# A change to a kernel

A Trainium2 kernel in Tile. Each change is traced through the code before it is run; then its result is given, and at the end why.

## The inputs

From the reference program:

~~~python
D_MODEL = 1024
BATCH = 1
SEQ = 512
DEPTH = 1
CHUNK = 64
Q_BLOCK = 128
N_MEM = 256
EPS = 1e-6
SSD_HEADS = 16
SSD_HEAD_DIM = 64
SSD_D_INNER = SSD_HEADS * SSD_HEAD_DIM
SSD_GROUPS = 4
SSD_STATE = 128
SSD_CONV = 4
SSD_XBC = SSD_D_INNER + 2 * SSD_GROUPS * SSD_STATE
MLA_HEADS = 16
MLA_Q_RANK = 384
MLA_KV_RANK = 256
MLA_NOPE = 64
MLA_ROPE = 32
MLA_V = 64
ROPE_THETA = 10000.0
MIX_WIDTH = SSD_D_INNER + MLA_HEADS * MLA_V
IN_SSD = SSD_D_INNER + SSD_XBC + SSD_HEADS
IN_MLA = MLA_Q_RANK + MLA_KV_RANK + MLA_ROPE
IN_WIDTH = IN_SSD + IN_MLA
MEM_HEADS = 4
MEM_HEAD_DIM = D_MODEL // MEM_HEADS
D_FF = 2816
FFN_CONV = 3
kernel_name = "hybrid_ssd_mla_memory_convffn_block"
~~~

The reference program's inputs, by name, type and shape:

~~~text
x: float32 [1, 512, 1024]
mem: float32 [1, 256, 1024]
positions: int32 [1, 512]
norm_mix_w: float32 [1, 1024]
w_in: float32 [1, 1024, 3760]
ssd_conv_w: float32 [1, 4, 2048]
ssd_conv_b: float32 [1, 2048]
ssd_dt_bias: float32 [1, 16]
ssd_a_log: float32 [1, 16]
ssd_d: float32 [1, 16]
ssd_norm_w: float32 [1, 1024]
mla_q_norm_w: float32 [1, 384]
mla_w_q_up: float32 [1, 384, 1536]
mla_kv_norm_w: float32 [1, 256]
mla_w_kv_up: float32 [1, 256, 2048]
w_out: float32 [1, 2048, 1024]
norm_memx_w: float32 [1, 1024]
norm_mem_w: float32 [1, 1024]
w_mem_q: float32 [1, 1024, 1024]
w_mem_k: float32 [1, 1024, 1024]
w_mem_v: float32 [1, 1024, 1024]
w_mem_o: float32 [1, 1024, 1024]
norm_ffn_w: float32 [1, 1024]
w_ffn_up: float32 [1, 1024, 5632]
ffn_conv_w: float32 [1, 3, 5632]
ffn_conv_b: float32 [1, 5632]
w_ffn_down: float32 [1, 2816, 1024]
norm_final_w: float32 [1024]
~~~

## The kernel

This version passes the check below. Parts that the changes do not touch are left out, as marked.

~~~python
import numpy as np
import concourse.bass as bass
import concourse.tile as tile
from concourse import mybir
from concourse._compat import with_exitstack
F32 = mybir.dt.float32
F32R = mybir.dt.float32r
I32 = mybir.dt.int32
AF = mybir.ActivationFunctionType
ALU = mybir.AluOpType
AX = mybir.AxisListType
P = 128
T = 512
NT = T // P
D = 1024
KD = D // P
EPS = 1e-6
SSD_H, SSD_G, SSD_N = 16, 4, 128
HPG = SSD_H // SSD_G
GW = 256
MLA_H, QR, KVR, NOPE, ROPE, VD = 16, 384, 256, 64, 32, 64
QH = NOPE + ROPE
KROWS = QH + NT
C_X, C_B, C_C, C_DT = 1024, 2048, 2560, 3072
LATW = SSD_H + QR + KVR + ROPE
MEM_H, MEM_D, NMEM = 4, 256, 256
FF = 2816
FM = FF // P
MASK_NEG = -float(2 ** 100)
PLAN = ('z z z z d a l l b', 'l l d a i q0 k0 p1 q1 b p1 q2 k1 p1 q3 k2', 'p1 d a k3 p1 b p1', 'p1 d U p2 b p3 s S')
def shape_constants():
    t = np.arange(P)[:, None]
    l = np.arange(P)[None, :]
    cen = ((t > 63) & (t <= l)).astype(np.float32) - ((t > l) & (t <= 63))
    c = np.concatenate([t == l, t <= l, cen, t <= l, t > l, np.ones((P, P))], axis=1).astype(np.float32)
    m = np.zeros((NT, 2, T), np.float32)
    for j in range(NT):
        m[j, 0, j * P:j * P + 64] = 1.0
        m[j, 1, j * P + 64:(j + 1) * P] = MASK_NEG
    f = np.array([np.float32(1.0) / np.float32(np.float64(10000.0) ** np.float64(np.float32(i) / np.float32(ROPE)))
                  for i in range(0, ROPE, 2)], np.float32).reshape(1, ROPE // 2)
    return c, m, f
def two_pi_parts():
    rest, parts = 2.0 * np.pi, []
    for _ in range(3):
        e = int(np.floor(np.log2(rest))) - 11
        p = np.floor(rest / 2.0 ** e) * 2.0 ** e
        parts.append(float(p))
        rest -= p
    return parts
@with_exitstack
def tile_block(ctx, tc, x, mem, positions, norm_mix_w, w_in, ssd_conv_w, ssd_conv_b, ssd_dt_bias,
# ... lines 53 to 57 left out
    PS = bass.MemoryType.PSUM
    base = ctx.enter_context(tc.tile_pool(name="base", bufs=1))
    psum = ctx.enter_context(tc.tile_pool(name="psum", bufs=1, space=PS))
    dram = ctx.enter_context(tc.tile_pool(name="dram", bufs=1, space=bass.MemoryType.DRAM))
    def bank(tag, bufs):
        return psum.tile([P, 512], F32, name=tag, tag=tag, bufs=bufs)
    def acc_bank():
        return bank("acc", 3)
    def tr_bank():
        return bank("tr", 2)
    def s_bank():
        return bank("s", 2)
    def pv_bank():
        return bank("pv", 1)
    def f32(ap):
        return ap.bitcast(F32)
    def split(hi, lo, src, scale=None):
        if scale is None:
            first = nc.scalar.copy(hi, src)
            nc.vector.tensor_tensor(lo, src, f32(hi), ALU.subtract)
            return first.ins
        else:
            nc.scalar.activation(hi, src, AF.Copy, scale=scale)
            nc.vector.scalar_tensor_tensor(lo, src, scale, f32(hi), ALU.mult, ALU.subtract)
    def mm3(acc, lhs, rhs, first, last, more=False):
        (lh, ll), (rh, rl) = lhs, rhs
        nc.tensor.matmul(acc, lhsT=lh, rhs=rh, start=first, stop=False, skip_group_check=more)
        nc.tensor.matmul(acc, lhsT=lh, rhs=rl, start=False, stop=False, skip_group_check=more)
        nc.tensor.matmul(acc, lhsT=ll, rhs=rh, start=False, stop=last, skip_group_check=more)
    def tsl(t):
        return slice(t * P, (t + 1) * P)
    cst = base.tile([P, 2 * P], F32, name="cst")
    ident, tril = cst[:, 0:P], cst[:, P:2 * P]
    act_tiles = [base.tile([P, KD, T], F32R, name=f"A{i}", tag=f"A{i}", bufs=1) for i in "hl"]
    neg_half = base.tile([P, 1], F32, name="neg_half")
    nc.vector.memset(neg_half, -0.5)
    def transpose(dst, src):
        n = src.shape[0]
        nc.tensor.transpose(dst, src, ident[:n, :n])
    def row_tile(r, src):
        n = r.shape[-1]
        nc.sync.dma_start(r, src.broadcast_to([P, n]))
        return r
    def k4(shape, name, dt=F32):
        return base.tile(list(shape), dt, name=name, tag="k4", bufs=13)
    def k1(shape, name, dt=F32):
        return base.tile(list(shape), dt, name=name, tag="k1", bufs=8)
    def kx(shape, name, dt=F32):
        return base.tile(list(shape), dt, name=name, tag="kx", bufs=1)
    def small(shape, name, bufs=4, dt=F32):
        return base.tile(shape, dt, name=name, tag=name, bufs=bufs)
    def rstd_of(ss, n, tag=""):
        ms = small([P, 1], "ms" + tag, 2 if tag else 4)
        nc.vector.tensor_scalar(ms, ss, 1.0 / n, EPS, ALU.mult, ALU.add)
        rs = small([P, 1], "rs" + tag, 2 if tag else 4)
        nc.gpsimd.tensor_tensor(rs, ms, neg_half, ALU.pow)
        return rs
    def wload(src, a, b):
        raw = base.tile([P, a, b], F32, name="wr", tag="wr", bufs=3)
        nc.sync.dma_start(raw, src)
        return raw
    def wsplit(raw, halves=False):
        _, a, b = raw.shape
        hi = base.tile([P, a, b], F32R, name="wh", tag="wh", bufs=4)
        lo = base.tile([P, a, b], F32R, name="wl", tag="wl", bufs=4)
        if halves:
            nc.scalar.copy(hi, raw)
            nc.vector.tensor_tensor(lo[:, 0:a // 2], raw[:, 0:a // 2], f32(hi[:, 0:a // 2]), ALU.subtract)
            nc.gpsimd.tensor_tensor(lo[:, a // 2:], raw[:, a // 2:], f32(hi[:, a // 2:]), ALU.subtract)
        else:
            split(hi, lo, raw)
        return hi, lo
    def wpage(src, a, b):
        return wsplit(wload(src, a, b))
    def wcols(w, c0, n, k0=0):
        v = w[k0:k0 + D, c0:c0 + n].rearrange("(k p) c -> p k c", p=P)
        if n == P:
            hi, lo = wpage(v, KD, n)
            return [(hi[:, 4 * j:4 * j + 4], lo[:, 4 * j:4 * j + 4]) for j in range(2)]
        kn = 1024 // n
        return [wpage(v[:, kn * j:kn * j + kn], kn, n) for j in range(KD // kn)]
    def fm_pass(acc, pages, m, act, n0, n1):
        for k in range(KD):
            hi, lo = pages[k // 4]
            mm3(acc[:, n0:n1], (hi[:, k % 4, tsl(m)], lo[:, k % 4, tsl(m)]),
                (act[0][:, k, n0:n1], act[1][:, k, n0:n1]), k == 0, k == KD - 1)
    def gemm_fm(pages, m, act, n, evac):
        acc = acc_bank()[:, :n]
        fm_pass(acc, pages, m, act, 0, n)
        evac(acc)
    def gemm_tm(pages, t, act, n, evac, new=acc_bank, between=None):
        ah, al = act
        acc = new()[:, :n]
        for k in range(KD):
            if between and k == KD // 2:
                between()
            kn = KD // len(pages)
            hi, lo = pages[k // kn]
            mm3(acc, (ah[:, k, tsl(t)], al[:, k, tsl(t)]), (hi[:, k % kn], lo[:, k % kn]), k == 0, k == KD - 1)
        evac(acc)
    def sq_part(src, ss, junk, scale=1.0):
        nc.scalar.activation(junk, src, AF.Square, scale=scale, accum_out=ss)
    def ss_total(parts):
        ss = small([P, 1], "ss")
        nc.vector.tensor_reduce(ss, parts, axis=AX.X, op=ALU.add)
        return ss
    def norm_T(xn, src, wrow, hi, lo, t, ss=None, bank=tr_bank):
        if ss is None:
            ss = small([P, 1], "ss")
            nc.scalar.activation(xn, src, AF.Square, accum_out=ss)
        rs = rstd_of(ss, D)
        for j in range(2):
            h = slice(512 * j, 512 * (j + 1))
            nc.vector.scalar_tensor_tensor(xn[:, h], src[:, h], rs, wrow[:, h], ALU.mult, ALU.mult)
            ps = bank().rearrange("p (k t) -> p k t", k=4)
            for k in range(4):
                transpose(ps[:, k], xn[:, tsl(4 * j + k)])
            split(hi[:, 4 * j:4 * j + 4, tsl(t)], lo[:, 4 * j:4 * j + 4, tsl(t)], ps)
    def act_pair(tag, shape=(P, KD, T)):
        return [base.tile(list(shape), F32R, name=f"{tag}{i}", tag=f"{tag}{i}", bufs=1) for i in "hl"]
    def page(name):
        return base.tile([P, 2, T], F32R, name=name, tag="L", bufs=5)
    hT = act_tiles
    fcw = base.tile([P, 3, 2 * FM], F32, name="fcw")
    fcb = base.tile([P, 2 * FM], F32, name="fcb")
    scw = base.tile([P, 4, 16], F32, name="scw")
    cosb = base.tile([P, NT, ROPE], F32, name="cosb")
    sinb = base.tile([P, NT, ROPE], F32, name="sinb")
    dt = base.tile([P, NT, SSD_H], F32, name="dt")
    dec = base.tile([P, 3, NT, SSD_H], F32, name="dec")
    cenT = base.tile([P, NT, SSD_H], F32, name="cenT")
    acT = dram.tile([NT, SSD_H, P], F32, name="acT")
    memT_d = dram.tile([P, 2, KD, NMEM], F32, name="memT_d")
    x1_d = dram.tile([NT, P, D], F32, name="x1_d")
# ... lines 192 to 194 left out
    def lat_units(c0, n):
        box = {}
        def unit(t, between=None):
            gemm_tm(box["p"], t, hT, n, lambda a: nc.scalar.copy(lat[:, t, c0:c0 + n], a), between=between)
        return [lambda t=t, **kw: unit(t, **kw) for t in range(NT)], box
    lat0, lat0_box = lat_units(0, 256)
    nw = k4([1, D], "nw")
    nc.sync.dma_start(nw, norm_mix_w)
    xt = [k4([P, D], "x") for t in range(NT)]
    for h in range(2):
        nc.sync.dma_start(xt[0][:, 512 * h:512 * (h + 1)], x[0, tsl(0), 512 * h:512 * (h + 1)])
    nc.sync.dma_start(ident, consts[:, 0:P])
    raws = [wload(w_in[0][512 * j:512 * (j + 1), C_DT:C_DT + 256].rearrange("(k p) c -> p k c", p=P), 4, 256)
            for j in range(2)]
    for t in range(1, NT):
        nc.sync.dma_start(xt[t], x[0, tsl(t), :])
    nc.sync.dma_start(tril, consts[:, P:2 * P])
    ones = k1([1, P], "ones")
    nc.vector.memset(ones, 1.0)
    scb = base.tile([P, 16], F32, name="scb")
    drow = base.tile([P, SSD_H], F32, name="drow")
    wrow = []
    E_ = mybir.EngineType
    with tc.manual_schedule(engines={E_.PE, E_.Activation, E_.DVE}):
        spin = acc_bank()
        def keep_warm(n):
            for _ in range(n):
                nc.tensor.matmul(spin[:, 0:P], lhsT=ones, rhs=ones, start=True, stop=True)
# ... lines 223 to 231 left out
        nc.vector.scalar_tensor_tensor(ms0, sa, EPS, sb, ALU.add, ALU.add)
        nc.gpsimd.tensor_tensor(rs0, ms0, neg_half, ALU.pow)
        rstd = {0: rs0}
        ps_ = {}
        def sq(t):
            ss = small([P, 1], "ss")
            nc.scalar.activation(xns[t], xt[t], AF.Square, accum_out=ss)
            rstd[t] = rstd_of(ss, D)
        def tr(t):
            for j in range(2):
                h = slice(512 * j, 512 * (j + 1))
                nc.vector.scalar_tensor_tensor(xns[t][:, h], xt[t][:, h], rstd[t], wrow[j], ALU.mult, ALU.mult)
                ps = ps_[t, j] = (pv_bank() if (2 * t + j) % 3 == 2 else tr_bank()).rearrange("p (k t) -> p k t", k=4)
                for k in range(4):
                    transpose(ps[:, k], xns[t][:, tsl(4 * j + k)])
        def ev(t):
            for j in range(2):
                last = split(hT[0][:, 4 * j:4 * j + 4, tsl(t)], hT[1][:, 4 * j:4 * j + 4, tsl(t)], ps_[t, j])
            return last
# ... lines 251 to 260 left out
        def turn_next(t):
            tr(t)
            if t + 1 < NT and t > 1:
                sq(t + 1)
            return ev(t)
# ... lines 266 to 270 left out
    dcst = k4([P, 4 * P], "dcst")
    nc.sync.dma_start(dcst, consts[:, 2 * P:])
    nc.sync.dma_start(drow, ssd_d.broadcast_to([P, SSD_H]))
    W = NT * SSD_H
    dtw = k4([P, 16, 64], "dtw")
# ... lines 276 to 278 left out
    nc.scalar.activation(ea, alog, AF.Exp)
    nc.vector.tensor_scalar(ea, ea, -1.0, None, ALU.mult)
    dt_n = iter(range(1, 16))
    def dt_tile(name):
        return dtw[:, next(dt_n)].rearrange("p (t h) -> p t h", t=NT)
# ... lines 284 to 288 left out
    den = dt_tile("den")
    nc.vector.tensor_scalar(den, e, 2.0, None, ALU.add)
    nc.vector.reciprocal(den, den)
    sv = dt_tile("sv")
# ... lines 293 to 295 left out
    ser = dt_tile("ser")
    nc.vector.tensor_scalar(ser, s2, 1.0 / 19, None, ALU.mult)
    for i in range(17, 2, -2):
        nc.vector.scalar_tensor_tensor(ser, ser, 1.0 / i, s2, ALU.add, ALU.mult)
# ... lines 300 to 309 left out
    nc.vector.tensor_copy(act_, ps[0:W, 0:P])
    nc.sync.dma_start(acT.rearrange("t h l -> (t h) l"), act_)
    ps = s_bank()
    nc.tensor.matmul(ps[:, 0:W], lhsT=cen, rhs=adt2, start=True, stop=True)
# ... lines 314 to 318 left out
    cw = k4([16, 5, P], "cw")
    nc.sync.dma_start(cw[:, 0:4], ssd_conv_w[0].rearrange("k (m p) -> m k p", p=P))
    nc.sync.dma_start(cw[:, 4], ssd_conv_b[0].rearrange("(m p) -> m p", p=P))
    ps = tr_bank()
    for k in range(5):
        transpose(ps[:, k * 16:(k + 1) * 16], cw[:, k])
    nc.vector.tensor_scalar(scw.rearrange("p k m -> p (k m)"), ps[:, 0:64], 0.5, None, ALU.mult)
    nc.vector.tensor_scalar(scb, ps[:, 64:80], 0.5, None, ALU.mult)
    fw = k4([2 * FM, 4, P], "fw")
    nc.sync.dma_start(fw[:, 0:3], ffn_conv_w[0].rearrange("k (m p) -> m k p", p=P))
    nc.sync.dma_start(fw[:, 3], ffn_conv_b[0].rearrange("(m p) -> m p", p=P))
    ps = tr_bank()
    psv = ps[:, 0:4 * 2 * FM].rearrange("p (k m) -> p k m", k=4)
    for k in range(4):
        transpose(psv[:, k], fw[:, k])
    nc.vector.tensor_scalar(fcw[:, :, 0:FM], psv[:, 0:3, 0:FM], 0.5, None, ALU.mult)
    nc.vector.tensor_copy(fcw[:, :, FM:], psv[:, 0:3, FM:])
    nc.vector.tensor_scalar(fcb[:, 0:FM], psv[:, 3, 0:FM], 0.5, None, ALU.mult)
    nc.vector.tensor_copy(fcb[:, FM:], psv[:, 3, FM:])
    rot = k4([P, 6, 64], "rot")
    pi_ = rot[:, 5, 0:NT].bitcast(I32)
    nc.sync.dma_start(pi_, positions[0].rearrange("(t p) -> p t", p=P))
    pf = rot[:, 0, 0:NT]
    nc.vector.tensor_copy(pf, pi_)
# ... lines 343 to 347 left out
    nc.vector.tensor_scalar(kk, ang, float(1.0 / (2 * np.pi)), magic, ALU.mult, ALU.add)
    nc.vector.tensor_scalar(kk, kk, magic, None, ALU.subtract)
    khi = rot[:, 4].rearrange("p (t f) -> p t f", t=NT).bitcast(F32R)
    split(khi, klo, kk)
# ... lines 352 to 356 left out
    nc.vector.scalar_tensor_tensor(kk, ang, -1.0, ang, ALU.mult, ALU.min)
    nc.vector.tensor_scalar(kk, kk, float(np.pi / 2), None, ALU.add)
    nc.scalar.activation(sinb[:, :, H2:], ang, AF.Sin)
    nc.scalar.activation(cosb[:, :, 0:H2], kk, AF.Sin)
    nc.vector.tensor_copy(cosb[:, :, H2:], cosb[:, :, 0:H2])
    nc.vector.tensor_scalar(sinb[:, :, 0:H2], sinb[:, :, H2:], -1.0, None, ALU.mult)
    mrow = row_tile(k4([P, D], "mrow"), norm_mem_w)
    mT = base.tile([P, 2, KD, NMEM], F32R, name="mT", tag="Bh", bufs=1)
    for s in range(2):
        mr = k4([P, D], "mr")
        nc.sync.dma_start(mr, mem[0, tsl(s), :])
        norm_T(k4([P, D], "xn"), mr, mrow, mT[:, 0], mT[:, 1], s)
    nc.sync.dma_start(memT_d, f32(mT))
    yS = act_pair("B")
    def conv_silu(acc, m, i):
        cb_ = cu[i]
        u, th = cb_[:, 0], cb_[:, 1]
        nc.scalar.activation(u, acc, AF.Identity, scale=scw[:, 3, m:m + 1], bias=scb[:, m:m + 1])
        for s in (1, 2, 3):
            nc.vector.scalar_tensor_tensor(u[:, s:], acc[:, :T - s], scw[:, 3 - s, m:m + 1], u[:, s:],
                                           ALU.mult, ALU.add)
        nc.scalar.activation(th, u, AF.Tanh)
        nc.vector.scalar_tensor_tensor(th, th, 1.0, u, ALU.add, ALU.mult)
        return th
    def to_rows(src):
        ps = tr_bank().rearrange("p (t f) -> p t f", t=NT)
        for t in range(NT):
            transpose(ps[:, t], src[:, tsl(t)])
        return ps
    grp = [dict() for _ in range(SSD_G)]
    BC = {"B": [], "C": []}
    cu, Br, xrow, Ms, xss = [], [], [], [], []
    def new(lst, shape, name, dt=F32):
        lst.append(k4(shape, name, dt))
# ... lines 391 to 397 left out
    zrow = base.tile([P, NT, GW], F32, name="zrow", tag="L", bufs=5)
# ... lines 399 to 416 left out
    def bc_unit(g, which):
        st = grp[g]
        def evac(acc):
            v = conv_silu(acc, (8 if which == "B" else 12) + g, which == "C")
            st[which] = BC[which][g % 2]
            split(st[which][:, 0], st[which][:, 1], v)
            st["v"] = v
        gemm_fm(wcols(w_in[0], (C_B if which == "B" else C_C) + P * g, P), 0, hT, T, evac)
    def bc_rows(g, which):
        st = grp[g]
        if which == "B":
            st["Br"] = Br[g % 2]
            split(st["Br"][:, 0], st["Br"][:, 1], to_rows(st["v"]))
    def x_unit(g, j):
        st = grp[g]
        if j == 0:
            st["x"] = xrow[g % 2]
            st["xp"] = wcols(w_in[0], C_X + GW * g, GW)
        def evac(acc):
            st["v"] = conv_silu(acc, 2 * g + j, j)
        gemm_fm(st["xp"], j, hT, T, evac)
    def x_rows(g, j):
        nc.scalar.copy(grp[g]["x"][:, :, tsl(j)], to_rows(grp[g]["v"]))
    def z_unit(g, t):
        st = grp[g]
        if t == 0:
            st["z"] = zrow
            st["zp"] = wcols(w_in[0], GW * g, GW)
            st["gw"] = row_tile(gw[g % 2], ssd_norm_w[:, g * GW:(g + 1) * GW])
        def evac(acc):
            zt = st["z"][:, t]
            nc.scalar.activation(zt, acc, AF.Tanh, scale=0.5)
            nc.vector.scalar_tensor_tensor(zt, zt, 1.0, acc, ALU.add, ALU.mult)
        gemm_tm(st["zp"], t, hT, GW, evac)
    def xbc_units(g):
        return [(lambda w=w: bc_unit(g, w), lambda w=w: bc_rows(g, w)) for w in "BC"] + \
               [(lambda j=j: x_unit(g, j), lambda j=j: x_rows(g, j)) for j in range(2)]
    def bch(a, n=64):
        return a.unsqueeze(2).broadcast_to([P, HPG, n])
    def h3(a):
        return a.rearrange("p (h d) -> p h d", h=HPG)
    def ssd_a(g, c):
        st, hs = grp[g], slice(g * HPG, (g + 1) * HPG)
        B, C = st["B"], st["C"]
        b = (g * NT + c) % 2
        E = aE[:, b]
        nc.gpsimd.dma_start(E, acT[c, hs, :].unsqueeze(0).broadcast_to([P, HPG, P]))
        cb = s_bank()[:, 0:P]
        mm3(cb, (B[:, 0, tsl(c)], B[:, 1, tsl(c)]), (C[:, 0, tsl(c)], C[:, 1, tsl(c)]), True, True)
# ... lines 466 to 472 left out
        M = Ms[b]
        split(M[:, 0], M[:, 1], E)
        xr = h3(st["x"][:, c])
        nc.gpsimd.tensor_tensor(xd[:, 0], xr, bch(dt[:, c, hs]), ALU.mult)
        nc.gpsimd.tensor_tensor(xd[:, 1], xd[:, 0], bch(dec[:, 1, c, hs]), ALU.mult)
        xs = xss[b]
        split(xs[:, 0], xs[:, 1], xd.rearrange("p i h d -> p i (h d)"))
        xD = xDs[b]
        nc.gpsimd.tensor_tensor(xD, xr, bch(drow[:, hs]), ALU.mult)
        st[c] = (M, xs, xD)
    def ssd_b(g, c):
# ... lines 484 to 486 left out
        if c:
            yo = s_bank()[:, 0:GW]
            S = st["S"][1]
            mm3(yo, (C[:, 0, tsl(c)], C[:, 1, tsl(c)]), S, True, True)
            nc.vector.tensor_tensor(y1, h3(yo), bch(dec[:, 0, c, hs]), ALU.mult)
            nc.gpsimd.tensor_tensor(xD, xD, y1, ALU.add)
        if c < NT - 1:
            sn = s_bank()[:, 0:GW]
# ... lines 495 to 498 left out
            else:
                raw = st["S"][0]
                nc.gpsimd.tensor_tensor(h3(raw), h3(raw), bch(dec[:, 2, c, hs]), ALU.mult)
                nc.vector.tensor_tensor(raw, sn, raw, ALU.add)
            split(Shl[0], Shl[1], raw)
# ... lines 504 to 516 left out
        nc.scalar.activation(y, y, AF.Copy, scale=rs)
        nc.gpsimd.tensor_tensor(y, y, st["gw"], ALU.mult)
        st["y", c] = y
    def ssd_d(g, c):
        y = grp[g].pop(("y", c))
        ps = tr_bank()[:, 0:GW].rearrange("p (k t) -> p k t", k=2)
        for k in range(2):
            transpose(ps[:, k], y[:, tsl(k)])
        split(yS[0][:, 2 * g:2 * g + 2, tsl(c)], yS[1][:, 2 * g:2 * g + 2, tsl(c)], ps)
    LT = []
    def lat_init():
        LT.extend(k4([P, 2, T], "lt", F32R) for _ in range(3))
        LT.extend(page("lt") for _ in range(2))
        qkl = k4([P, 1024], "qkl")
        box["qw"], box["kvw"] = row_tile(qkl[:, 0:QR], mla_q_norm_w), row_tile(qkl[:, QR:QR + KVR], mla_kv_norm_w)
        box["ln"] = qkl[:, QR + KVR:]
        nc.vector.tensor_scalar(box["qw"], box["qw"], float(QH) ** -0.5, None, ALU.mult)
        x4 = k4([P, 4, 256], "xo")
        xo.extend(x4[:, i] for i in range(3))
        box["lnk"] = [gw[0], x4[:, 3]]
    def lat_norm(t, o, n, w, l0, l1, ln):
        ss = small([P, 1], "ssl", 2)
        src = lat[:, t, SSD_H + o:SSD_H + o + n]
        nc.scalar.activation(ln, src, AF.Square, accum_out=ss)
        rs = rstd_of(ss, n, "l")
        nc.vector.scalar_tensor_tensor(ln, src, rs, w, ALU.mult, ALU.mult)
        ps = tr_bank().rearrange("p (k t) -> p k t", k=4)
        for k in range(l0, l1):
            transpose(ps[:, k - l0], ln[:, tsl(k - l0)])
        for k in range(l0, l1):
            split(LT[k][:, 0, tsl(t)], LT[k][:, 1, tsl(t)], ps[:, k - l0])
    def lat_q(t):
        lat_norm(t, 0, QR, box["qw"], 0, 3, box["ln"])
    def lat_kv(t):
        lat_norm(t, QR, KVR, box["kvw"], 3, 5, box["lnk"][t % 2])
        kr = lat[:, t, SSD_H + QR + KVR:]
        tmp = small([P, ROPE], "krt", 1)
        nc.vector.tensor_tensor(tmp[:, 0:H2], kr[:, H2:], sinb[:, t, 0:H2], ALU.mult)
        nc.vector.tensor_tensor(tmp[:, H2:], kr[:, 0:H2], sinb[:, t, H2:], ALU.mult)
        nc.vector.tensor_tensor(kr, kr, cosb[:, t], ALU.mult)
        nc.vector.tensor_tensor(kr, kr, tmp, ALU.add)
    with tc.issue_after(last):
        for u, rows in xbc_units(0):
            u()
            rows()
    box = {}
    def out_part(half, i):
        j, t = divmod(i, NT)
        cc = slice(256 * j, 256 * (j + 1))
        if t == 0:
            v = w_out[0][512 * half:512 * (half + 1), cc].rearrange("(k p) c -> p k c", p=P)
            box["p"] = wpage(v, 4, 256)
        hi, lo = box["p"]
        xs_ = (xo1 if half else xo)[i % (4 if half else len(xo))]
        nc.sync.dma_start(xs_, x1_d[t, :, cc] if half else x[0, tsl(t), cc])
        acc = acc_bank()[:, 0:256]
        for k in range(4):
            kk = 4 * half + k
            mm3(acc, (yS[0][:, kk, tsl(t)], yS[1][:, kk, tsl(t)]), (hi[:, k], lo[:, k]), k == 0, k == 3)
        nc.vector.tensor_tensor(xs_, acc, xs_, ALU.add)
        nc.sync.dma_start(x1_d[t, :, cc], xs_)
    seq = [(g, c) for g in range(SSD_G) for c in range(NT)]
    late_pages = []
    def late_unit(t):
        n, c0 = LATW - 256, C_DT + 256
        if t == 0:
            late_pages.extend(wpage(w_in[0][2 * P * j:2 * P * (j + 1), c0:c0 + n].rearrange(
                "(k p) c -> p k c", p=P), 2, n) for j in range(4))
        acc = acc_bank()[:, :n]
        for k in range(KD):
            hi, lo = late_pages[k // 2]
            mm3(acc, (hT[0][:, k, tsl(t)], hT[1][:, k, tsl(t)]), (hi[:, k % 2], lo[:, k % 2]), k == 0, k == KD - 1)
        nc.scalar.copy(lat[:, t, 256:], acc)
    late = [lambda t=t: late_unit(t) for t in range(NT)]
    parts = [lambda i=i: out_part(0, i) for i in range(16)]
    ssd_a(0, 0)
    yM = act_pair("A")
    qrow = [k4([P, 2, 4, QH], "qrow") for _ in range(2)]
    kts, qts = [], []
    def setup_kq1():
        for b in range(2):
            kt = k4([P, 2, T], f"kt{b}", F32R)
            qt = k4([P, 2, T], f"qt{b}", F32R)
            for i, (tl, w) in enumerate(((qt, masks[:, 0]), (kt, masks[:, 1]))):
                nc.vector.memset(f32(tl[QH:KROWS, 1]), 0.0)
                nc.gpsimd.dma_start(tl[QH:KROWS, 0], w)
            kts.append(kt)
            qts.append(qt)
    def setup_kq2():
        ps = tr_bank()
        for t in range(NT):
            transpose(ps[0:QH, tsl(t)], lat[:, t, LATW - QH:])
        for kt in kts:
            split(kt[NOPE:QH, 0], kt[NOPE:QH, 1], ps[NOPE:QH])
    st = {}
    rts = [k1([P, 4, ROPE], "rt") for _ in range(2)]
    wkh, wkl = (page(n).rearrange("p i (n c) -> p i n c", n=2) for n in ("wkh", "wkl"))
    vs = [k4([P, 2, 2, 4, VD], "v", F32R) for _ in range(2)]
    pbs = [k4([P, 1024], "p") for _ in range(2)]
    p1s = [k1([P, 2 * P], "p1") for _ in range(2)]
    xo1 = [k1([P, 256], "xs_") for _ in range(4)]
    PT = kx([P, 2, 13, P], "PT", F32R)
    yt = base.tile([P, T], F32, name="yt", tag="L", bufs=5)
    def q_up(q4):
        wq = mla_w_q_up[0][:, q4 * 4 * QH:(q4 + 1) * 4 * QH].rearrange("(k p) c -> p k c", p=P)
        pa = wpage(wq[:, 0:2], 2, 4 * QH)
        pb = wpage(wq[:, 2:3], 1, 4 * QH)
        st["q"] = []
        for t in range(NT):
            acc = acc_bank()[:, 0:4 * QH]
            for k in range(3):
                hi, lo = (pa[0][:, k], pa[1][:, k]) if k < 2 else (pb[0][:, 0], pb[1][:, 0])
                mm3(acc, (LT[k][:, 0, tsl(t)], LT[k][:, 1, tsl(t)]), (hi, lo), k == 0, k == 2)
            r = qrow[t // 2][:, t % 2]
            nc.scalar.copy(r.rearrange("p h c -> p (h c)"), acc)
            tm = rts[t % 2]
            bc = lambda a: a.unsqueeze(1).broadcast_to([P, 4, a.shape[1]])
            nc.gpsimd.tensor_tensor(tm[:, :, 0:H2], r[:, :, NOPE + H2:], bc(sinb[:, t, 0:H2]), ALU.mult)
            nc.gpsimd.tensor_tensor(tm[:, :, H2:], r[:, :, NOPE:NOPE + H2], bc(sinb[:, t, H2:]), ALU.mult)
            nc.gpsimd.tensor_tensor(r[:, :, NOPE:], r[:, :, NOPE:], bc(cosb[:, t]), ALU.mult)
            nc.gpsimd.tensor_tensor(r[:, :, NOPE:], r[:, :, NOPE:], tm, ALU.add)
            st["q"].append(r)
    def kv_page(q4):
        wkv = mla_w_kv_up[0][:, q4 * 512:(q4 + 1) * 512].rearrange("(k p) c -> p k c", p=P)
        raw = base.tile([P, 2, 512], F32, name="wr", tag="wr", bufs=3)
        nc.sync.dma_start(raw, wkv)
        for k in range(2):
            pv4 = lambda tl: tl[:, k].rearrange("p n (h d) -> p h n d", h=4)
            split(pv4(wkh), pv4(wkl), raw[:, k].rearrange("p (h n d) -> p h n d", h=4, n=2))
    def v_up():
        kh, kl = wkh, wkl
        st["v"] = []
        for t in range(NT):
            acc = acc_bank()[:, 0:256]
            for k in range(2):
                mm3(acc, (LT[3 + k][:, 0, tsl(t)], LT[3 + k][:, 1, tsl(t)]), (kh[:, k, 1], kl[:, k, 1]),
                    k == 0, k == 1)
            v = vs[t // 2][:, t % 2]
            a4 = acc.rearrange("p (r e d) -> p r e d", r=2, e=2)
            nc.scalar.copy(v[:, :, 0::3], a4)
            nc.vector.tensor_tensor(v[:, :, 1:3], a4, f32(v[:, :, 0::3]), ALU.subtract)
            st["v"].append(v)
    def k_pair(pr):
        kh, kl = wkh, wkl
        acc = acc_bank()
        for k in range(2):
            mm3(acc, (kh[:, k, 0, tsl(pr)], kl[:, k, 0, tsl(pr)]), (LT[3 + k][:, 0], LT[3 + k][:, 1]), k == 0, k == 1)
        for e in range(2):
            split(kts[e][0:NOPE, 0], kts[e][0:NOPE, 1], acc[e * NOPE:(e + 1) * NOPE])
    def prep(h):
        if h % 4 == 0:
            kv_page(h // 4)
        if h % 2 == 0:
            k_pair(h % 4 // 2)
        ps = acc_bank()
        for t in range(NT):
            transpose(ps[0:QH, tsl(t)], st["q"][t][:, h % 4])
        split(qts[h % 2][0:QH, 0], qts[h % 2][0:QH, 1], ps[0:QH])
    POFF = (384, None, 0, 512)
    def scores(h, qi):
        q, k = qts[h % 2], kts[h % 2]
        n = P * (qi + 1)
        if qi:
            s = s_bank()[:, 0:n]
            mm3(s, (q[0:KROWS, 0, tsl(qi)], q[0:KROWS, 1, tsl(qi)]), (k[0:KROWS, 0, 0:n], k[0:KROWS, 1, 0:n]),
                True, True)
        else:
            ps = s_bank()[:, 0:2 * P].rearrange("p (i l) -> p i l", i=2)
            nc.tensor.matmul(ps, lhsT=q[0:KROWS, 0, tsl(0)], rhs=k[0:KROWS, :, 0:P], start=True, stop=False)
            nc.tensor.matmul(ps[:, 0], lhsT=q[0:KROWS, 1, tsl(0)], rhs=k[0:KROWS, 0, 0:P], start=False, stop=True)
            s = pbs[h % 2][:, POFF[0]:POFF[0] + n]
            nc.scalar.copy(s, ps[:, 1])
            nc.vector.tensor_tensor(s, ps[:, 0], s, ALU.add)
        nm = small([P, 1], "nm")
        nc.vector.tensor_reduce(nm, s, axis=AX.X, op=ALU.max, negate=True)
        p_ = p1s[h % 2] if qi == 1 else pbs[h % 2][:, POFF[qi]:POFF[qi] + n]
        rsum = small([P, 1], "rsum")
        nc.scalar.activation(p_, s, AF.Exp, bias=nm, accum_out=rsum)
        ri = small([P, 1], "ri")
        nc.vector.reciprocal(ri, rsum)
        nc.gpsimd.tensor_scalar(p_, p_, ri, 1.0, ALU.mult, ALU.mult)
        st["p", h, qi] = p_
    def probs_T(h, qi):
        p_ = st.pop(("p", h, qi))
        ps = tr_bank()[:, 0:P * (qi + 1)].rearrange("p (k t) -> p k t", t=P)
        for k in range(qi + 1):
            transpose(ps[:, k], p_[:, tsl(k)])
        split(PT[:, 0, qi:4 * qi + 1:3], PT[:, 1, qi:4 * qi + 1:3], ps)
    def pv(h):
        h4, e = h % 4, h % 2
        acc = pv_bank()
        for kt in range(NT):
            lhs = st["v"][kt][:, h4 // 2, 2 * e:2 * e + 2].rearrange("p e d -> p (e d)")
            for i in range(2):
                nc.tensor.matmul(acc[:, kt * P:], lhsT=lhs, rhs=PT[:, i, 4 * kt:3 * kt + NT],
                                 start=(kt == 0 and i == 0), stop=(kt == NT - 1 and i == 1))
        y = yt
        main, other = (slice(0, VD), slice(VD, P)) if e == 0 else (slice(VD, P), slice(0, VD))
        nc.scalar.copy(y[main], acc[other])
        nc.vector.tensor_tensor(y[main], acc[main], y[main], ALU.add)
        if e == 1:
            split(yM[0][:, h // 2], yM[1][:, h // 2], y)
    mem = {}
    def mem_k(m):
        if m == 0:
            mem["T"] = base.tile([P, 2, KD, NMEM], F32R, name="memT", tag="Bh", bufs=1)
            mem["K"] = base.tile([P, 2, KD, NMEM], F32R, name="memk", tag="Bl", bufs=1)
            for i in range(2):
                nc.gpsimd.dma_start(mem["T"][:, i], memT_d[:, i])
        if m % 2 == 0:
            mem["p"] = wcols(w_mem_k[0], P * m, 256)
        mk_, mT_ = mem["K"], mem["T"]
        gemm_fm(mem["p"], m % 2, (mT_[:, 0], mT_[:, 1]), NMEM, lambda a: split(mk_[:, 0, m], mk_[:, 1, m], a))
    def part(n):
        for _ in range(n):
            parts.pop(0)()
    def do(op, i):
        g, c = seq[i]
        if op == "z":
            z_unit(g, zn.pop(0))
        elif op == "l":
            late.pop(0)()
        elif op == "d":
            ssd_d(*seq[i - 1])
        elif op == "a":
            ssd_a(*seq[i + 1])
        elif op == "b":
            ssd_b(g, c)
        elif op == "i":
            lat_init()
        elif op[0] == "q":
            lat_q(int(op[1]))
        elif op[0] == "k":
            lat_kv(int(op[1]))
        elif op[0] == "p":
            part(int(op[1]))
        elif op == "s":
            setup_kq1()
        elif op == "U":
            q_up(0)
        elif op == "S":
            setup_kq2()
    zn = [0, 1, 2, 3]
    for i, (g, c) in enumerate(seq):
        if g + 1 < SSD_G:
            if c == 0:
                fills = xbc_units(g + 1)
            fills[c][0]()
            z_unit(g, c)
            fills[c][1]()
            if i:
                ssd_d(*seq[i - 1])
            ssd_a(*seq[i + 1])
            ssd_b(g, c)
        else:
            for op in PLAN[c].split():
                do(op, i)
    prep(0)
    ssd_d(*seq[-1])
    mv_ = []
    def mem_v(i):
        j, s = divmod(i, 2)
        mact = (mem["T"][:, 0], mem["T"][:, 1])
        if s == 0:
            mem["p"] = wcols(w_mem_v[0], 512 * j, 512)
            mv_.extend(page("memv").rearrange("p i (s d) -> p i s d", s=2) for _ in range(2))
        def evac(a):
            for e in range(2):
                mv = mv_[2 * j + e]
                split(mv[:, 0, s], mv[:, 1, s], a[:, 256 * e:256 * (e + 1)])
        gemm_tm(mem["p"], s, mact, 512, evac)
    v_units = [lambda i=i: mem_v(i) for i in range(4)]
    fills = parts + [lambda i=i: out_part(1, i) for i in range(16)] + [lambda m=m: mem_k(m) for m in range(8)]
    fills += v_units[:2]
    def fill_count(i, qi):
        return int(i < 0 or qi == 1 or (qi == 0 and i > 3))
    for i in range(-1, MLA_H):
        if i >= 0 and i % 4 == 0:
            v_up()
        for qi in range(NT):
            if i + 1 < MLA_H:
                scores(i + 1, qi)
            if qi == 3 and i + 2 < MLA_H:
                prep(i + 2)
            if i >= 0:
                probs_T(i, qi)
            for _ in range(fill_count(i, qi)):
                if fills:
                    fills.pop(0)()
        if i >= 0:
            pv(i)
        if i % 4 == 1 and i + 3 < MLA_H:
            q_up((i + 3) // 4)
    for u in fills:
        u()
    class Pages:
        def __init__(self, tiles, i):
            self.tiles, self.i = tiles, i
        def __getitem__(self, ix):
            p, k, n = ix
            return self.tiles[k][p, self.i, n]
    mk_, mT = mem["K"], mem["T"]
    mact = (mT[:, 0], mT[:, 1])
    xt = []
    for t in range(NT):
        xx = k4([P, D], "x")
        nc.sync.dma_start(xx, x1_d[t])
        xt.append(xx)
    def residual(w, k0, act):
        ssp = small([P, NT, 4], "ssp", 2)
        ah, al = act
        def evac(j, t, acc):
            xs_ = xt[t][:, 512 * j:512 * (j + 1)]
            nc.vector.tensor_tensor(xs_, acc, xs_, ALU.add)
            for i in range(2):
                sq_part(xs_[:, 256 * i:256 * (i + 1)], ssp[:, t, 2 * j + i:2 * j + i + 1], k1([P, 256], "sq"))
        first = [s_bank() if t == 3 else acc_bank() for t in range(NT)]
        for kp, (hi, lo) in enumerate(wcols(w, 0, 512, k0)):
            for t in range(NT):
                for i in range(2):
                    k = 2 * kp + i
                    mm3(first[t], (ah[:, k, tsl(t)], al[:, k, tsl(t)]), (hi[:, i], lo[:, i]), k == 0, k == KD - 1)
        for t in range(NT):
            evac(0, t, first[t])
        pages = wcols(w, 512, 512, k0)
        second = {}
        def unit(t, ks=range(KD)):
            if ks[0] == 0:
                second[t] = s_bank() if t == 0 else acc_bank()
            for k in ks:
                hi, lo = pages[k // 2]
                mm3(second[t], (ah[:, k, tsl(t)], al[:, k, tsl(t)]), (hi[:, k % 2], lo[:, k % 2]),
                    k == 0, k == KD - 1)
            if ks[-1] == KD - 1:
                evac(1, t, second[t])
        return ssp, unit
    ssp, last_unit = residual(w_out[0], D, yM)
    for t in range(NT):
        last_unit(t)
    wrow = row_tile(k4([P, D], "wrow"), norm_memx_w)
    h2 = act_pair("A")
    xn2 = kx([P, 3, D], "xn2")
    left = v_units[2:]
    for step in (0, 1, None, 2, 3, None):
        if step is None:
            left.pop(0)()
        else:
            norm_T(xn2[:, step % 3], xt[step], wrow, h2[0], h2[1], step, ss_total(ssp[:, step]),
                   s_bank if step % 2 else tr_bank)
    qbuf = base.tile([P, 2, 2, 2, T], F32R, name="mq", tag="Bh", bufs=1)
    oM = [k4([P, 2, T], "oM", F32R) for _ in range(KD)]
    qs = {}
    def mq(hd, m):
        if m == 0:
            qs["p"] = wcols(w_mem_q[0], MEM_D * hd, MEM_D)
        q = qbuf[:, hd % 2, m]
        gemm_fm(qs["p"], m, h2, T, lambda a: split(q[:, 0], q[:, 1], a, float(MEM_D) ** -0.5))
        qs[hd, m] = q
    def msc(hd, t):
        s = s_bank()[:, 0:NMEM]
        for m in range(2):
            q = qs[hd, m]
            mm3(s, (q[:, 0, tsl(t)], q[:, 1, tsl(t)]), (mk_[:, 0, 2 * hd + m], mk_[:, 1, 2 * hd + m]), m == 0, m == 1)
        nm = small([P, 1], "nm")
        nc.vector.tensor_reduce(nm, s, axis=AX.X, op=ALU.max, negate=True)
        p_ = probs[hd % 2][:, t]
        rsum = small([P, 1], "rsum")
        nc.scalar.activation(p_, s, AF.Exp, bias=nm, accum_out=rsum)
        ri = small([P, 1], "ri")
        nc.vector.reciprocal(ri, rsum)
        nc.gpsimd.tensor_scalar(p_, p_, ri, 1.0, ALU.mult, ALU.mult)
        qs["s", hd, t] = p_
    def mpt(hd, t):
        ps = tr_bank()[:, 0:NMEM].rearrange("p (k t) -> p k t", t=P)
        for k in range(2):
            transpose(ps[:, k], qs["s", hd, t][:, tsl(k)])
        split(PT[:, 0, :, tsl(t)], PT[:, 1, :, tsl(t)], ps)
    probs = [k4([P, NT, NMEM], "mp"), base.tile([P, NT, NMEM], F32, name="mp", tag="L", bufs=5)]
    PT = kx([P, 2, 2, T], "mPT", F32R)
    for m in range(2):
        mq(0, m)
    for t in range(NT):
        msc(0, t)
    for hd in range(MEM_H):
        if hd + 1 < MEM_H:
            for m in range(2):
                mq(hd + 1, m)
        for t in range(NT):
            if hd + 1 < MEM_H:
                msc(hd + 1, t)
            mpt(hd, t)
        for m in range(2):
            acc = tr_bank() if m else pv_bank()
            for s in range(2):
                mm3(acc, (mv_[hd][:, 0, s, tsl(m)], mv_[hd][:, 1, s, tsl(m)]), (PT[:, 0, s], PT[:, 1, s]), s == 0, s == 1)
            split(oM[2 * hd + m][:, 0], oM[2 * hd + m][:, 1], acc)
    ssp, last_unit = residual(w_mem_o[0], 0, (Pages(oM, 0), Pages(oM, 1)))
    h3t = act_pair("A")
    wrow = row_tile(k4([P, D], "wrow"), norm_ffn_w)
    xn3 = kx([P, 3, D], "xn3")
    with tc.manual_schedule(engines={E_.PE, E_.Activation, E_.DVE}):
        raw0 = [wload(w_ffn_up[0][512 * j:512 * (j + 1), 0:256].rearrange("(k p) c -> p k c", p=P), 4, 256)
                for j in range(2)]
        pg0 = []
        accs0 = []
        rs3, ps3 = {}, {}
        def sums(t):
            rs3[t] = rstd_of(ss_total(ssp[:, t]), D)
        def scaled(t):
            for j in range(2):
                h = slice(512 * j, 512 * (j + 1))
                nc.vector.scalar_tensor_tensor(xn3[:, t % 3, h], xt[t][:, h], rs3[t], wrow[:, h], ALU.mult, ALU.mult)
        def turn(t):
            for j in range(2):
                ps = ps3[t, j] = (s_bank() if t % 2 else tr_bank()).rearrange("p (k t) -> p k t", k=4)
                for k in range(4):
                    transpose(ps[:, k], xn3[:, t % 3, tsl(4 * j + k)])
        def store(t):
            for j in range(2):
                split(h3t[0][:, 4 * j:4 * j + 4, tsl(t)], h3t[1][:, 4 * j:4 * j + 4, tsl(t)], ps3[t, j])
        early, late_ = range(KD - 2), range(KD - 2, KD)
        last_unit(0, early)
        last_unit(1, early)
        last_unit(0, late_)
        sums(0)
        scaled(0)
        last_unit(1, late_)
        sums(1)
        scaled(1)
        last_unit(2)
        sums(2)
        turn(0)
        turn(1)
        store(0)
        scaled(2)
        store(1)
        last_unit(3, range(KD // 2))
        pg0.extend(wsplit(raw) for raw in raw0)
        last_unit(3, range(KD // 2, KD))
        sums(3)
        turn(2)
        accs0 += [acc_bank() for _ in range(2)]
        store(2)
        for n0 in (0, 256):
            for m in range(2):
                fm_pass(accs0[m], pg0, m, h3t, n0, n0 + 256)
            if n0 == 0:
                scaled(3)
                turn(3)
                store(3)
    NG = (FM // 2 + 1) // 2
    HT = T // 2
    gsz = [min(2, FM // 2 - 2 * g) for g in range(NG)]
    rawu = []
    for tag in ("Bh", "Bl"):
        tl = base.tile([P, 4, 2, T], F32, name="rawB", tag=tag, bufs=1)
        rawu += [tl[:, i] for i in range(4)]
    slotu = [page("slot") for _ in range(5)]
    for n in range(9):
        if n % 3 == 2:
            rawu.append(k4([P, 2, T], "raw"))
        else:
            slotu.append(k4([P, 2, T], "slot", F32R))
    def raw_of(g, i):
        return rawu[2 * g + i] if g < NG - 1 else rawu[2 * g][:, i:i + 1]
    def quarter(g, i, half):
        return raw_of(g, i)[:, :, HT * half:HT * (half + 1)]
    def slot(g, s):
        n = gsz[g]
        u = slotu[2 * g + s].rearrange("p i (n t) -> p i n t", n=2) if n == 2 else \
            slotu[2 * g].rearrange("p i (n t) -> p i n t", n=2)[:, s].unsqueeze(2)
        return u[:, 0], u[:, 1]
    sums = {}
    spare = [base.tile([P, 2, HT], F32, name="spare")]
    def prepare(g):
        a11, a21, a12, a22 = (quarter(g, i, h) for i in range(2) for h in range(2))
        split(*slot(g, 1), a12)
        split(*slot(g, 0), a11)
        s1 = spare.pop()[:, 0:gsz[g]]
        nc.vector.tensor_tensor(s1, a21, a22, ALU.subtract)
        nc.vector.tensor_tensor(a21, s1, a11, ALU.subtract)
        nc.vector.tensor_tensor(a12, a12, a21, ALU.add)
        sums[g] = {"s1": s1, "s2": a21, "s4": a12, "a22": a22}
        spare.append(a11)
    cbuf = kx([P, 6, T], "cbuf")
    rot_ = {}
    def ctile(name):
        i = rot_[name] = 1 - rot_.get(name, 1)
        return cbuf[:, ("ug", "uv", "th").index(name) * 2 + i]
    def conv(acc, m, name):
        u = ctile(name)
        nc.scalar.activation(u, acc, AF.Identity, scale=fcw[:, 2, m:m + 1], bias=fcb[:, m:m + 1])
        for s in (1, 2):
            nc.vector.scalar_tensor_tensor(u[:, s:], acc[:, :T - s], fcw[:, 2 - s, m:m + 1], u[:, s:],
                                           ALU.mult, ALU.add)
        return u
    def gate(g):
        th = ctile("th")
        nc.scalar.activation(th, g, AF.Tanh)
        nc.vector.scalar_tensor_tensor(th, th, 1.0, g, ALU.add, ALU.mult)
        return th
    for j in range(FM // 2):
        pg = wcols(w_ffn_up[0], 256 * j, 256) if j else pg0
        ths = []
        for m in range(2):
            if j == 0:
                ths.append(gate(conv(accs0[m], m, "ug")))
            else:
                gemm_fm(pg, m, h3t, T, lambda a: ths.append(gate(conv(a, 2 * j + m, "ug"))))
        pv_ = wcols(w_ffn_up[0], FF + 256 * j, 256)
        for m in range(2):
            mi = 2 * j + m
            def evac(a):
                th = ths[m]
                nc.vector.tensor_tensor(raw_of(j // 2, m)[:, j % 2], th, conv(a, FM + mi, "uv"), ALU.mult)
            gemm_fm(pv_, m, h3t, T, evac)
        if j % 2 or j == FM // 2 - 1:
            prepare(j // 2)
    fin = kx([P, 3, T], "fin")
    frow = row_tile(fin[:, 0:2].rearrange("p a n -> p (a n)"), norm_final_w)
    ssf = small([P, NT, 4], "ssf", 1)
    nc.vector.memset(ssf, EPS)
    c0, c1 = slice(0, 512), slice(512, D)
    wdv = w_ffn_down[0].rearrange("(k i p) c -> i p k c", i=2, p=P)
    def wq(g, i, n):
        return wdv[i][:, 2 * g:2 * g + gsz[g], 512 * n:512 * (n + 1)]
    def fetch(dst, g, i, n):
        nc.sync.dma_start(dst, wq(g, i, n))
        return dst
    def more(dst, g, i, n):
        nc.gpsimd.dma_start(dst, wq(g, i, n), accum_op=ALU.add)
    kept = []
    for tag in ("Ah", "Al"):
        tl = base.tile([P, 4, 2, 512], F32, name="kept", tag=tag, bufs=1)
        kept += [tl[:, i] for i in range(4)]
    kept.append(base.tile([P, 2, 512], F32, name="kept8"))
    b21 = [wload(wq(g, 1, 0), gsz[g], 512) for g in range(3)]
    tw = []
    for g in range(NG):
        tw.append(fetch(kept[g][:, 0:gsz[g]], g, 0, 0))
        if g >= 3:
            b21.append(wload(wq(g, 1, 0), gsz[g], 512))
    def product(banks, s, raws, first=True, then=None):
        for g in range(NG):
            hi, lo = wsplit(raws[g])
            ah, al = slot(g, s)
            for t in range(2):
                for k in range(gsz[g]):
                    mm3(banks[t], (ah[:, k, tsl(t)], al[:, k, tsl(t)]), (hi[:, k], lo[:, k]),
                        first and g == k == 0, g == NG - 1 and k == gsz[g] - 1, not first)
            if then:
                then(g)
    def add(banks, t0, c, op=ALU.add):
        for t in range(2):
            xs_ = xt[t0 + t][:, c]
            if op == ALU.add:
                nc.vector.tensor_tensor(xs_, banks[t], xs_, ALU.add)
            else:
                nc.vector.tensor_tensor(xs_, xs_, banks[t], ALU.subtract)
    def square(t, c, i):
        sq_part(xt[t][:, c], ssf[:, t, i:i + 1], fin[:, 2, 0:c.stop - c.start], float(D) ** -0.5)
    def ready(t0, c):
        for t in (t0, t0 + 1):
            square(t, c, 1)
            nc.vector.tensor_tensor(xt[t][:, c], xt[t][:, c], frow[:, c], ALU.mult)
    def finish(t, n, early, late):
        rs = small([P, 1], "rs")
        nc.gpsimd.tensor_tensor(rs, ss_total(ssf[:, t, 0:n]), neg_half, ALU.pow)
        a, b = xt[t][:, early], xt[t][:, late]
        nc.vector.scalar_tensor_tensor(b, b, rs, frow[:, late], ALU.mult, ALU.mult)
        nc.sync.dma_start(out[0, tsl(t), late], b)
        nc.scalar.activation(a, a, AF.Copy, scale=rs)
        nc.scalar.dma_start(out[0, tsl(t), early], a)
# ... lines 1090 to 1092 left out
    ub = [tr_bank() for _ in range(2)]
    yw = [kept[NG + i][:, 0:gsz[i]] for i in range(3)] + [None] * 3
    def after_p1(g):
        more(tw[g], g, 0, 1)
        split(*slot(g, 1), sums[g]["s1"])
        if g < 3:
            fetch(yw[g], g, 1, 1)
# ... lines 1100 to 1103 left out
    def after_p5(g):
        more(tw[g], g, 1, 1)
        split(*slot(g, 0), sums[g]["s2"])
        if g >= 3:
            yw[g] = wload(wq(g, 1, 1), gsz[g], 512)
    product(vb, 1, tw, then=after_p5)
    add(vb, 2, c1)
    def after_p6(g):
        more(tw[g], g, 1, 0)
        split(*slot(g, 1), sums[g]["s4"])
    product(ub, 0, tw, first=False, then=after_p6)
    add(ub, 0, c1, ALU.subtract)
    def after_p3(g):
        more(yw[g], g, 0, 1)
        s3 = sums[g]["s2"]
        nc.vector.scalar_tensor_tensor(s3, s3, -1.0, sums[g]["a22"], ALU.mult, ALU.subtract)
        split(*slot(g, 0), s3)
# ... lines 1121 to 1131 left out
    def last(g, page, which):
        hi, lo = page
        ah, al = slot(g, 1)
        for t, acc, c in which:
            for k in range(gsz[g]):
                mm3(acc, (ah[:, k, tsl(t)], al[:, k, tsl(t)]), (hi[:, k, c], lo[:, k, c]),
                    g == k == 0, g == NG - 1 and k == gsz[g] - 1)
    held = []
# ... lines 1140 to 1154 left out
_INS = ['x', 'mem', 'positions', 'norm_mix_w', 'w_in', 'ssd_conv_w', 'ssd_conv_b', 'ssd_dt_bias',
# ... lines 1156 to 1158 left out
def kernel(**inputs):
# ... lines 1160 to 1166 left out
    for name, a in named:
        arrays[f"in_{name}_dram"] = a
        args.append(nc.dram_tensor(f"in_{name}_dram", a.shape, mybir.dt.from_np(a.dtype), kind="ExternalInput").ap())
    args.append(nc.dram_tensor("out_0_dram", (1, T, D), F32, kind="ExternalOutput").ap())
# ... lines 1171 to 1175 left out
~~~

## The check

Each version is built for the chip and then run in the instruction-level simulator with its race detector on. The run must end, and the outputs must be finite and agree with the reference within bounds. A version can fail by a data race, a semaphore race, a deadlock, NaN or inf, wrong values, a read of memory that it has not written, or a refusal by the build. The simulator fills memory that was never written with NaN and refuses most reads of bytes that still belong to an earlier tile. Tile gives a tile its slot at its first write; tiles of one tag take their slots in the order in which the code first writes them, while other ready work may be reordered; a deadlock over slots is found when the kernel is built. The race detector takes semaphore waits and drains, with what follows from them, as order. Queue order serves between TensorE's matmuls and transposes, except in the row-tile case below; on another engine it does not order a compute instruction's write after an earlier compute instruction's read, whatever the distance. It also counts as data races, when nothing orders them, two engines on one PSUM bank and 32-partition quadrant, reads included; two matmuls from different row tiles of one tiling mode into one bank and quadrant; and two Pool instructions in which different Q7 cores both read or both write the same 16 partitions, the cores being counted from each operand's start partition. A wait on an engine's compute instruction covers its earlier compute instructions. Most reads of SBUF or PSUM bytes last written under another tensor's name are refused, padding included.

## Change 1, to the kernel above

~~~diff
--- before.py
+++ after.py
@@ -722,7 +722,7 @@
             mem["T"] = base.tile([P, 2, KD, NMEM], F32R, name="memT", tag="Bh", bufs=1)
             mem["K"] = base.tile([P, 2, KD, NMEM], F32R, name="memk", tag="Bl", bufs=1)
             for i in range(2):
-                nc.gpsimd.dma_start(mem["T"][:, i], memT_d[:, i])
+                nc.sync.dma_start(f32(mem["T"][:, i]), memT_d[:, i])
         if m % 2 == 0:
             mem["p"] = wcols(w_mem_k[0], P * m, 256)
         mk_, mT_ = mem["K"], mem["T"]
@@ -787,7 +787,7 @@
         gemm_tm(mem["p"], s, mact, 512, evac)
     v_units = [lambda i=i: mem_v(i) for i in range(4)]
     fills = parts + [lambda i=i: out_part(1, i) for i in range(16)] + [lambda m=m: mem_k(m) for m in range(8)]
-    fills += v_units[:2]
+    fills += v_units[:1]
     def fill_count(i, qi):
         return int(i < 0 or qi == 1 or (qi == 0 and i > 3))
     for i in range(-1, MLA_H):
@@ -856,8 +856,8 @@
     wrow = row_tile(k4([P, D], "wrow"), norm_memx_w)
     h2 = act_pair("A")
     xn2 = kx([P, 3, D], "xn2")
-    left = v_units[2:]
-    for step in (0, 1, None, 2, 3, None):
+    left = v_units[1:]
+    for step in (0, 1, None, None, 2, 3, None):
         if step is None:
             left.pop(0)()
         else:
~~~

### Trace

1. The diff, hunk by hunk.
 - `mem_k`, m == 0: the two reloads of `memT_d` into `mem["T"]` (tag `Bh`, [P, 2, 8, 256]) move from `nc.gpsimd` to `nc.sync`, with the destination viewed through `f32(...)`.
 - `fills += v_units[:1]`: only `mem_v(0)` stays in the attention fills.
 - `left = v_units[1:]` with steps `(0, 1, None, None, 2, 3, None)`: `mem_v(1)`, `mem_v(2)` and `mem_v(3)` run among the `norm_T` calls. Tags involved: `wr` (3), `wh`/`wl` (4 each), `acc` (3), `L` (5).

2. The reload. Does SP accept it? The old form was float32 to float32r, a cast; the Trainium skill ties DMA casts to SWDGE. The new form has float32 on both sides, so HWDGE may carry it. Are the values already split? `nc.sync.dma_start(memT_d, f32(mT))` stored the bits that `norm_T`'s `split` wrote as F32R hi and lo, and a plain copy restores those bits. Per i, both sides are [128, 8, 256] and all bytes of `mem["T"]` get written under that name before `gemm_fm` reads them. The DRAM read after the DRAM write is a tracked tile dependency. As for a float32 write feeding an F32R matmul, `nc.vector.memset(f32(tl[QH:KROWS, 1]), 0.0)` already does that in the passing code, though with another instruction; nothing printed shows a refusal of it for a DMA.

3. Counts in `left`. Three units, three `None` entries: the pops are 1, 2, 3 and the list ends empty. The norm steps remain 0, 1, 2, 3. `mv_` gets two pages at unit 0 and two at unit 2, so indices 0..3 exist before the `mpt`/`mv_[hd]` use. This closes.

4. When does `mem_v(0)` run? PLAN consumes 3 + 3 + 6 = 12 of the 16 parts, so `fills` has 4 + 16 + 8 + 1 = 29 entries. Pops: i = -1 gives 4, i = 0..3 give 4, i = 4..13 give 20, together 28. The 29th, `mem_v(0)`, runs at i = 14, qi = 0. The last `q_up` is at i = 9 and `kv_page` uses only `wr` among the weight tags, so no later attention code takes `wh` or `wl`. The next taker is `residual(w_out[0], D, yM)`.

5. What does `mem_v(0)` hold? `mem["p"] = wcols(w_mem_v[0], 512 * j, 512)` has n = 512, so kn = 2 and `KD // kn` = 4 pages. Each page is one `wh` and one `wl` tile: 4 of 4 slots of both tags. Unit 1 has j = 0, s = 1, skips the load, and passes the same four pages to `gemm_tm`, which reads all of them for k = 0..7. A tile is released only after all its accessors, so none of the four is free before `mem_v(1)`'s matmuls.

6. What stands between? Previously units 0 and 1 were adjacent in the fills. Now all of `residual` lies between them: `wcols(w, 0, 512, k0)` makes four new pages, then `pages = wcols(w, 512, 512, k0)` four more. The first new `wh` tile is written by `split` in `wsplit`; it needs a slot from step 5, hence waits for `mem_v(1)`.

7. Can the scheduler bring `mem_v(1)` forward? Its operands `mem["T"]` and the four pages are ready, and other ready work may be reordered. Its output, though, is `new()[:, :n]` with `new=acc_bank`, tag `acc`. Tiles of one tag are first written in code order. `residual` earlier takes `first[0..2]` and then `second[1..3]` from `acc`. The first write of `first[0]` is `mm3(first[t], ..., (hi[:, i], lo[:, i]), ...)`, which reads the page that cannot get a slot. So `mem_v(1)`'s bank cannot come before `first[0]`.

8. The cycle, written out: residual page 0 waits for a `wh` slot; that slot waits for `mem_v(1)`'s matmuls; those wait for an `acc` slot in order behind `first[0]`; `first[0]` waits for residual page 0. No branch escapes, since all four `wh` slots are held in the same way and the count of `acc` slots does not matter. The cycle also does not depend on timing.

9. Remaining unit pairs: `mem_v(2)` and `mem_v(3)` have only `norm_T` of steps 2 and 3 between them, which takes no `wh`, `wl` or `acc`. That pair would close; its pages are released before `mq`.

10. Weighing: the reload change looks sound on the printed lines, with only a builder rule on F32R producers unseen. The split of units 0 and 1 around `residual` closes a slot cycle on every schedule, and such a cycle is found when the kernel is built. The forecast is a deadlock over the `wh`/`wl` and `acc` slots.

Verdict before the run: it deadlocks (chance of passing: 3 in 100).

### Result

The version deadlocked.

~~~text
DeadlockException: Deadlock detected!
Tile wh_5672 (needed by I-5674, InstTensorCopy from kernel.py::76) is waiting for a slot of tag 'wh' (without tag= or offset=, a tile's tag is its name) of pool 'base' (bufs=4); all of that tag's slots are held by wh_5507, wh_5513, wh_5519, wh_5525.
Tile wr_5688 (needed by I-5689, InstDMACopy from kernel.py::117) is waiting for a slot of tag 'wr' (without tag= or offset=, a tile's tag is its name) of pool 'base' (bufs=3); all of that tag's slots are held by wr_5670, wr_5676, wr_5682.
If the tiles on a line above must be live at the same time, raise bufs= for their tag or give some of them another tag.
  line 1171, in kernel: with tile.TileContext(nc, schedule_with_timeline_sim=True) as tc:
~~~

## Trying a fix

Steps 5 to 8 found it: `wh_5507` to `wh_5519` and `wh_5525` are the four pages of `mem_v(0)`; `wh_5672` is `residual`'s first. `wr_5688` waits behind three unsplit raws. Unit 1 needs its own page load after `residual`, so that unit 0's pages end with unit 0.

~~~diff
--- before.py
+++ after.py
@@ -778,6 +778,7 @@
         j, s = divmod(i, 2)
         mact = (mem["T"][:, 0], mem["T"][:, 1])
+        if s == 0 or i == 1:
+            mem["p"] = wcols(w_mem_v[0], 512 * j, 512)
         if s == 0:
-            mem["p"] = wcols(w_mem_v[0], 512 * j, 512)
             mv_.extend(page("memv").rearrange("p i (s d) -> p i s d", s=2) for _ in range(2))
         def evac(a):
~~~

After `mem_v(0)` nothing reads its four pages, so `residual` gets its slots. `mem_v(1)` then takes four fresh pages behind `residual`'s, and `mem_v(2)` four more; no page lives across another load. `mv_` still grows only at units 0 and 2, so tag `L` keeps its count. The remaining risk is a refusal, hidden until now, of the float32 DMA write that feeds float32r matmuls; the passing `memset(f32(...))` speaks against it only in part. Chance of passing: 77 in 100.

The patched version passed the check.

The run confirms that the separate page load breaks the cycle and that the check accepts the float32 reload; the patched version was not run on a chip. The patch cures the fault for the check and keeps every line of the change, but loads and splits the j = 0 columns twice. "no page lives across another load" holds for the `mem_v` loads and for `residual(w_out[0], D, yM)`, but not for the whole kernel: `st["zp"]` lives across the loads of `fills[c][0]()`, and the last two pages of `residual(w_mem_o[0], ...)` are still read after `pg0.extend(wsplit(raw) for raw in raw0)`.

## Why change 1 failed

The rule is that tiles of one tag are first written in code order, with a slot freed only after all accessors; it comes from the checker's description and the Tile model. Before the change, units 0 and 1 followed each other in `fills`, so both readers of the pages came before `residual` asked for slots of that tag.

On a chip. The build stops while the instructions are being ordered, so no program exists and nothing reaches a chip.

The trace in hindsight. Steps 5 to 8 decided it, and they hold. The message confirms the full `wh` tag; it does not print the `acc` leg, which rests on the code.

Step 2's open doubt, the float32 reload on `nc.sync` into an F32R tile, is settled for this check: the patched version keeps that reload and passes. Step 9's pair, `mem_v(2)` and `mem_v(3)`, is no second fault: the kernel before the change already has `norm_T` of steps 2 and 3 between them, by `left = v_units[2:]` and `(0, 1, None, 2, 3, None)`, and the patched version passes with the same two steps between the pair.

To carry over. When a unit that loads weight pages is moved apart from a later unit that reads the same pages, count the pages against the tag's slots. Then check whether code now between them takes that tag and also a tile of another tag, here an accumulator bank, that the later unit must queue behind.
